# A change to a kernel

A Trainium2 kernel in raw Bass. Each change is traced through the code before it is run; then its result is given, and at the end why.

## The inputs

From the reference program:

~~~python
D_MODEL = 1024
BATCH = 1
SEQ = 256
DEPTH = 2
DEC_BATCH = 8
DEC_SEQ = 16
PAST_LEN = 512
CHUNK = 64
N_A = max(1, DEPTH // 2)
N_B = DEPTH - N_A
EPS = 1e-6
D_FF = 2816
PLE_DIM = 256
SSM_EXPAND = 2
D_INNER = SSM_EXPAND * D_MODEL
SSM_HEAD_DIM = 64
SSM_HEADS = D_INNER // SSM_HEAD_DIM
SSM_GROUPS = 4
SSM_HPG = SSM_HEADS // SSM_GROUPS
D_STATE = 128
CONV_W = 4
GN = SSM_GROUPS * D_STATE
CONV_DIM = D_INNER + 2 * GN
IN_A = D_INNER + CONV_DIM + SSM_HEADS
SSD_CHUNK = CHUNK
MLA_HEADS = 16
Q_LORA = 512
KV_LORA = 256
QK_NOPE = 64
QK_ROPE = 32
V_HEAD = 64
ROPE_BASE = 10000.0
ATTN_SCALE = (QK_NOPE + QK_ROPE) ** -0.5
Q_BLOCK = 128
kernel_name = 'yoco_ssd_mla_macaron_stream_step'
~~~

The reference program's inputs, by name, type and shape:

~~~text
x_prompt: float32 [1, 256, 1024]
x_sample: float32 [8, 16, 1024]
p_prompt: float32 [2, 1, 256, 256]
p_sample: float32 [2, 8, 16, 256]
state_conv: float32 [1, 8, 3, 3072]
state_ssm: float32 [1, 8, 32, 64, 128]
cache_kv_latent: float32 [8, 512, 256]
cache_k_rope: float32 [8, 512, 32]
ln_ffn1: float32 [2, 1024]
w1_gate: float32 [2, 1024, 2816]
w1_up: float32 [2, 1024, 2816]
w1_down: float32 [2, 2816, 1024]
ln_mix: float32 [2, 1024]
ln_ffn2: float32 [2, 1024]
w2_gate: float32 [2, 1024, 2816]
w2_up: float32 [2, 1024, 2816]
w2_down: float32 [2, 2816, 1024]
ln_ple: float32 [2, 1024]
w_ple_in: float32 [2, 256, 1024]
w_ple_gate: float32 [2, 1024, 1024]
a_in_proj: float32 [1, 1024, 5152]
a_conv_w: float32 [1, 4, 3072]
a_conv_b: float32 [1, 3072]
a_dt_bias: float32 [1, 32]
a_A_log: float32 [1, 32]
a_D: float32 [1, 32]
a_norm: float32 [1, 2048]
a_out_proj: float32 [1, 2048, 1024]
ln_kv: float32 [1024]
w_kv_a: float32 [1024, 288]
kv_norm: float32 [256]
kr_norm: float32 [32]
w_kv_b: float32 [256, 2048]
k_norm: float32 [64]
b_w_dq: float32 [1, 1024, 512]
b_q_norm: float32 [1, 512]
b_w_q_b: float32 [1, 512, 1536]
b_qn_nope: float32 [1, 64]
b_qn_rope: float32 [1, 32]
b_w_o: float32 [1, 1024, 1024]
~~~

## The kernel

This version passes the check below. Parts that the changes do not touch are left out, as marked.

~~~python
import concourse.bass as bass
from concourse import mybir
from contextlib import ExitStack
import numpy as np
F32 = mybir.dt.float32
F32R = mybir.dt.float32r
ALU = mybir.AluOpType
ACT = mybir.ActivationFunctionType
AX = mybir.AxisListType
P = 128
D_MODEL = 1024
SEQ, STREAMS, STEPS = 256, 8, 16
TOK = SEQ + STREAMS * STEPS
TT = TOK // P
KD = D_MODEL // P
# ... lines 16 to 19 left out
HEADS, HD, GROUPS, N = 32, 64, 4, 128
# ... lines 21 to 25 left out
KEYS = PAST + STEPS
MH, NOPE, ROPE, VH = 16, 64, 32, 64
QD = NOPE + ROPE
Q_LORA, KV_LORA = 512, 256
SCALE = (NOPE + ROPE) ** -0.5
EPS = 1e-6
SLOTS = 4
# ... lines 33 to 37 left out
BASE, WIDTH = {}, []
# ... lines 39 to 44 left out
NORMS = 8
# ... lines 46 to 57 left out
def build(nc, T):
    ctx = ExitStack()
    with ctx:
        def sb(name, shape, dt=F32, c=ctx):
            return c.enter_context(nc.sbuf_tensor(name, shape, dt))
        def sem(name):
            return ctx.enter_context(nc.semaphore(name))
        h = sb("h", [P, KD, TOK])
        xh = sb("xh", [P, KD, TOK], F32R)
        xl = sb("xl", [P, KD, TOK], F32R)
# ... lines 68 to 74 stand in the diff
        rstd = sb("rstd", [P, 2, TOK])
        sqt = sb("sqt", [P, TOK])
        sqacc = sb("sqacc", [P, 2, TOK])
        rows = sb("rows", [P, 2, TT])
        pair = [ctx.enter_context(nc.psum_tensor(f"pair{i}", [P, 2, 512], F32)) for i in range(4)]
        bank = [pair[i // 2][:, i % 2, :] for i in range(8)]
# ... lines 81 to 124 left out
            S = sb("S", [P, STREAMS, 512], F32, ssd)
# ... lines 126 to 137 left out
        with ExitStack() as mla:
            lowA = sb("lowA", [P, 4096], F32, mla)
            lowB = sb("lowB", [P, 4096], F32, mla)
            lowC = sb("lowC", [P, 2048], F32, mla)
# ... lines 142 to 145 left out
            wkh = sb("wkh", [P, 2, MH * NOPE], F32R, mla)
# ... lines 147 to 150 left out
            cTh = sb("cTh", [P, 2, 2, KEYS], F32R, mla)
# ... lines 152 to 155 left out
            rsc = sb("rsc", [P, TT, 8], F32, mla)
# ... lines 157 to 161 left out
            sq5 = sb("sq5", [P, 2, 512], F32, mla)
            rsn = sb("rsn", [P, MH], F32, mla)
            kn = sb("kn", [P, 2, 8 * QD], F32, mla)
            Pb = sb("Pb", [P, 2, 640], F32, mla)
            gq = sb("gq", [P, 3], F32, mla)
            sm = sb("sm", [P, 96], F32, mla)
# ... lines 168 to 182 left out
        q_sin = knf[:, 1408:1536].rearrange("p (h d) -> p h d", h=4)
        PT = rstd
        gr = sq5[:, 1, 480:512]
        rsT = std
        rsT2 = sqt
# ... lines 188 to 195 stand in the diff
        kraw = sq5[:, :, :].rearrange("p a c -> p (a c)")[0:3 * ROPE, 0:KEYS]
        def q_stack(b):
            return (xh if b < STREAMS // 2 else xl)[:, 2 * (b % 4):2 * (b % 4) + 2, SEQ:TOK]
        def k_stack(b):
            return wkh[0:3 * ROPE, b % 2, 0:KEYS]
# ... lines 201 to 203 left out
        blk = sem("blk")
# ... lines 205 to 215 left out
        xl_ready = sem("xl_ready")
# ... lines 217 to 274 left out
        rt_ps = sem("rt_ps")
        rows_ready = sem("rows_ready")
# ... lines 277 to 280 left out
        cT_ready = sem("cT_ready")
# ... lines 282 to 297 left out
        rs_ev = sem("rs_ev")
        rs_st = sem("rs_st")
        rk_ld = [sem(f"rk_ld{i}") for i in range(2)]
        s_added = sem("s_added")
# ... lines 302 to 308 stand in the diff
        q_sum = sem("q_sum")
        q_std = sem("q_std")
        gq_ready = sem("gq_ready")
        qb_evac = sem("qb_evac")
# ... lines 313 to 315 left out
        w_ld = sem("w_ld")
# ... lines 317 to 346 left out
        MIX, PI, PG, KV, DQ, QB, WO = (BASE[x] for x in ("mix", "pi0", "pg0", "kv", "dq", "qb", "wo"))
# ... lines 348 to 350 left out
        EX_BANK = (0, 1, 4, 5)
# ... lines 352 to 354 left out
        CRED = SLOTS
        IN_BANK = (6, 7, 1, 2, 6, 7, 6, 7, 6, 7)
# ... lines 357 to 376 left out
        def tiles(t, w=P):
            return slice(t * w, (t + 1) * w)
        def bc(ap, shape, axis):
            return ap.unsqueeze(axis).broadcast_to(shape)
# ... lines 381 to 396 left out
        def _(sp):
            sp.dma_start(h[:, 0:4, :], T["x"][:, 0:4, :]).then_inc(x_ld[0], 16)
            sp.dma_start(gains[:, :, :], T["gains"]).then_inc(x_ld[0], 16)
            sp.dma_start(raw[:, 0, :], T["stream"][0]).then_inc(raw_loaded[0], 16)
            sp.dma_start(h[:, 4:8, :], T["x"][:, 4:8, :]).then_inc(x_ld[1], 16)
            for r in range(1, SLOTS):
                sp.dma_start(raw[:, r, :], T["stream"][r]).then_inc(raw_loaded[r], 16)
# ... lines 404 to 440 left out
        def _(pool):
            c = [KD]
            def step(ins):
                c[0] += 1
                ins.then_inc(sq_step, 1)
                pool.wait_ge(sq_step, c[0])
# ... lines 447 to 456 left out
            pool.memset(ones[:, :], 1.0).then_inc(filled, 1)
            pool.memset(xp[:, :, :], 0.0).then_inc(filled, 1)
            pool.dma_start(ident[:, :], T["ident"]).then_inc(const_ld, 16)
            for t, name in ((cstate, "cstate"), (cw, "cw"), (dcol, "dcol"), (ang, "ang"), (mask, "mask"),
                            (same, "same"), (ind, "ind"), (par, "par"), (dts, "dts")):
                pool.dma_start(t[:], T[name]).then_inc(const_ld, 16)
# ... lines 463 to 469 left out
            pool.wait_ge(blk, CRED + MIX)
            pool.dma_start(S[:, :, :], T["ssm"][0]).then_inc(s_ld, 16)
            pool.memset(Cm[:, :, :], 0.0).then_inc(filled, 1)
            for g in range(GROUPS):
# ... lines 474 to 485 left out
                pool.dma_start(T["ssm_p"][g], S1[:, :]).then_inc(s1_store, 16)
# ... lines 487 to 493 left out
                pool.dma_start(T["ssm_s"][g], S[:, :, :]).then_inc(s_store, 16)
                if g < GROUPS - 1:
                    pool.wait_ge(s_store, 16 * (g + 1))
                    pool.dma_start(S[:, :, :], T["ssm"][g + 1]).then_inc(s_ld, 16)
            c[0] += KD
            pool.wait_ge(cout_ready, KC)
            pool.dma_start(T["conv"], cout[:, :, :]).then_inc(out_st, 16)
# ... lines 501 to 504 left out
            pool.dma_start(praw, T["p"][0]).then_inc(p_ld, 16)
            pool.dma_start(kvg, T["kvg"]).then_inc(p_ld, 16)
            pool.dma_start(cosr[:], T["cos"]).then_inc(p_ld, 16)
            pool.dma_start(sinr[:], T["sin"]).then_inc(p_ld, 16)
            pool.memset(krow[:, :, :], 0.0).then_inc(filled, 1)
            squares(3)
            squares(4)
            pool.wait_ge(kv_done, TT)
            pool.dma_start(T["kvl"], ckv[:, :, :]).then_inc(out_st, 16)
# ... lines 514 to 520 stand in the diff
            pool.dma_start(wv[:], T["wv"]).then_inc(w_ld, 16)
            pool.wait_ge(gq_ready, 2)
            for e in range(4 * TT):
                t, H2, x, qr = e % TT, ROPE // 2, q_rope(e), q_rows(e)[:, :, NOPE:QD]
                xs_ = q_sin
                pool.wait_ge(qb_evac, e + 1)
# ... lines 527 to 531 left out
                pool.tensor_tensor(qr[:, :, H2:ROPE], qr[:, :, H2:ROPE], xs_[:, :, 0:H2], ALU.add).then_inc(q_rows_ready, 1)
            pool.wait_ge(out_st, 16 * 3)
            pool.wait_ge(cT_ready, 1)
            pool.dma_start(mk, T["mk"]).then_inc(mask_ld, 16)
            pool.dma_start(kr_rows, krT[NOPE:QD, SEQ:TOK]).then_inc(rope_ld, 16)
            pool.memset(Pb[:, :, KEYS:640], 0.0).then_inc(filled, 1)
            for b in range(STREAMS):
                if b >= 2:
                    pool.wait_ge(past_ps, 8 * (b - 1))
                pool.dma_start(cTb[:, b % 2, :, 0:PAST], T["cacheT"][b]).then_inc(c_ld[b % 2], 16)
# ... lines 542 to 545 left out
                elif b == 3:
                    pool.wait_ge(stack_hi, 2)
                    for x in (xh, xl):
                        for r in range(2):
                            pool.dma_start(x[ROPE * r:ROPE * r + ROPE, :, SEQ:TOK], x[NOPE:QD, :, SEQ:TOK]).then_inc(rope_ld, 16)
            for x in range(0, MH, MH // 4):
                pool.wait_ge(qk_ps, x + MH // 4)
                pool.dma_start(wkT[0:QD, x:x + MH // 4], T["wkT"][:, x:x + MH // 4]).then_inc(wkT_ld, 16)
            def past_keys(b):
                if b < 2:
                    pool.wait_ge(past_ps, 8 * (STREAMS - 1 + b))
                    pool.dma_start(cTb[:, b, :, 0:PAST], T["cacheT"][b]).then_inc(c_ld[b], 16)
                else:
                    pool.wait_ge(qc_ps, 8)
                    pool.wait_ge(past_lo, STREAMS + b)
                    pool.dma_start(craw, T["cacheT"][b]).then_inc(c_ld[b % 2], 16)
            def past_rope(b):
# ... lines 563 to 566 left out
                pool.dma_start(kraw[:, 0:PAST], T["krcT"][b]).then_inc(rope_ld, 16)
# ... lines 568 to 587 left out
            pool.dma_start(praw, T["p"][1]).then_inc(p_ld, 16)
            squares(7)
            for k in range(KD):
                pool.wait_ge(h_new, 8 * NORMS + k + 1)
                pool.dma_start(T["y"][:, k, :], h[:, k, :]).then_inc(out_st, 16)
            pool.wait_ge(out_st, 16 * (3 + KD))
        @block.scalar
        def _(act):
            A = nc.scalar.activation
            c = [0]
            def step(ins):
                c[0] += 1
                ins.then_inc(act_chain, 1)
                act.wait_ge(act_chain, c[0])
            def hi_split(n, i=0):
                if n >= NBLK:
                    return
                r = n % SLOTS
                act.wait_ge(raw_loaded[r], i * 16 + 16 * (n // SLOTS + 1))
                act.wait_ge(blk, i * SLOTS + (n + 1))
                w = WIDTH[n]
                A(whi[:, r, 0:w], raw[:, r, 0:w], ACT.Copy).then_inc(hi_ready, 1)
            def norm_std(m):
                act.preload_act_table(ACT.Sqrt)
                act.wait_ge(ms_ready, m + (m < 5))
                A(std[:, :], bank[NORM_BANK[m]][:, 0:TOK], ACT.Sqrt, bias=EPS, scale=1.0 / D_MODEL).then_inc(std_ready, 1)
# ... lines 614 to 684 left out
            def in_proj(g, b):
# ... lines 686 to 691 left out
                if b < 6:
# ... lines 693 to 695 left out
                    A(cy[:, s, 0:CW], xp[:, s, 0:CW], ACT.Identity, bias=cw[:, ch, CONV_W:CONV_W + 1],
                      scale=cw[:, ch, 0:1]).then_inc(c0_ready, 1)
# ... lines 698 to 810 left out
            A(rows[:, 0, :], bank[5][:, 0:TT], ACT.Sqrt, bias=EPS, scale=1.0 / D_INNER).then_inc(y_std, 1)
            hi_split(n + 3)
            act.wait_ge(y_sum_ps, 2)
            A(rstd[:, 0, :], bank[5][:, 0:TOK], ACT.Copy).then_inc(y_std, 1)
# ... lines 815 to 832 left out
            act.wait_ge(blk, CRED + PG + KD)
# ... lines 834 to 838 left out
            def token_std(m, x):
                act.wait_ge(rt_ps, x + 1)
                A(rows[:, x, :], bank[4][:, 0:TT], ACT.Sqrt, bias=EPS, scale=1.0 / D_MODEL).then_inc(row_std, 1)
            token_std(4, 0)
            norm_std(4)
            for t in range(TT):
                act.wait_ge(kvr_ready, t + 1)
                A(sq5[:, 0, 0:256], kvr[:, t, 0:256], ACT.Square, accum_out=rsc[:, t, 0:1])
                step(A(sq5[:, 0, 256:288], kvr[:, t, 256:288], ACT.Square, accum_out=rsc[:, t, 1:2]))
                A(rsc[:, t, 2:3], rsc[:, t, 0:1], ACT.Sqrt, bias=EPS, scale=1.0 / KV_LORA)
                A(rsc[:, t, 3:4], rsc[:, t, 1:2], ACT.Sqrt, bias=EPS, scale=1.0 / ROPE).then_inc(kv_std, 1)
            gate_up(2)
            act.wait_ge(cT_ps, 1)
            for k in range(2):
# ... lines 853 to 878 stand in the diff
                src = bank[6 + e % 2][0:QD, :].rearrange("p (h t) -> p h t", h=4)
                if t < 2:
                    A(Qp[0:QD, 4 * cg:4 * cg + 4, tiles(t)], src, ACT.Copy, scale=gq[0:QD, 2:3]).then_inc(q_kept, 1)
                else:
                    A(Qs[0:QD, :, 4 * cg:4 * cg + 4, :],
                      bank[6 + e % 2][0:QD, :].rearrange("p (h b q) -> p b h q", h=4, q=STEPS),
                      ACT.Copy, scale=gq[0:QD, 2:3]).then_inc(q_kept, 1)
            act.wait_ge(gq_ready, 1)
            for cg in range(4):
# ... lines 888 to 893 stand in the diff
                        q_square(0)
                    if t < 2:
                        q_square(e + 1)
                    o = 24 * (e % 2)
                    act.wait_ge(q_sum, e + 1)
                    A(sm[:, o + 8:o + 12], sm[:, o:o + 4], ACT.Sqrt, bias=EPS, scale=1.0 / NOPE)
                    A(sm[:, o + 12:o + 16], sm[:, o + 4:o + 8], ACT.Sqrt, bias=EPS, scale=1.0 / ROPE).then_inc(q_std, 1)
# ... lines 901 to 904 left out
            def key_square(w):
# ... lines 906 to 909 left out
                A(sq5[:, w % 2, :], bank[EX_BANK[w % 4]][:, :], ACT.Square).then_inc(key_sq, 1)
# ... lines 911 to 920 left out
            for w in range(ITEMS):
                if w + 1 < ITEMS:
                    key_square(w + 1)
                o = 48 + 24 * (w % 2)
                act.wait_ge(key_sum, w + 1)
# ... lines 926 to 932 stand in the diff
                act.wait_ge(vp_ps, v + 1)
                A(Vp[:, v // 2, 512 * (v % 2):512 * (v % 2) + 512], bank[6 + v % 2][:, :], ACT.Copy).then_inc(vp_ev, 1)
            def past_split(b):
                act.wait_ge(c_ld[b % 2], 16 * (b // 2 + 1))
                A(cTh[:, b % 2, :, 0:PAST], cTb[:, b % 2, :, 0:PAST], ACT.Copy).then_inc(past_hi, 1)
            def past_square(w):
# ... lines 939 to 943 left out
                A(kn[:, w % 2, 0:512], bank[w % 2][:, :], ACT.Square).then_inc(past_sq, 1)
            def p_exp(x):
# ... lines 946 to 948 left out
                A(Pb[:, s, 128:384], Pb[:, s, 128:384], ACT.Exp, bias=sm[:, o + 3:o + 4], scale=SCALE,
                  accum_out=sm[:, o + 5:o + 6]).then_inc(p_exp_ready, 1)
# ... lines 951 to 955 left out
            def p_turned(x):
                act.wait_ge(pt_ps, x + 1)
                A(PT[:, x % 2, :], bank[2 if x % 2 else 6][:, 0:384], ACT.Copy).then_inc(pt_ev, 1)
# ... lines 959 to 962 left out
            def keys_split(b):
# ... lines 964 to 968 left out
                A(cTh[:, s, :, PAST:KEYS], cT[:, :, SEQ + STEPS * b:SEQ + STEPS * b + STEPS], ACT.Copy).then_inc(past_hi, 1)
            value_evac(3)
            past_split(1)
            for y in range(MH // 2):
# ... lines 973 to 976 left out
                if y == 0:
                    A(rsT2[0:MH, P:2 * P], bank[2][0:MH, 384:512], ACT.Copy).then_inc(rs_ev, 1)
# ... lines 979 to 984 left out
                else:
# ... lines 986 to 988 left out
                    A(rsT2[0:6 * MH, 0:P], bank[2][0:6 * MH, 3 * P:4 * P], ACT.Copy).then_inc(rs_ev, 1)
                past_square(8 * y + 5)
                act.wait_ge(po_ps, 2 * y + 2)
                A(xh[:, y, 0:SEQ], bank[7 if y % 2 else 3][:, 0:SEQ], ACT.Copy).then_inc(oh_ready, 1)
# ... lines 993 to 995 left out
                if y in (1, 2):
                    z = (xh, xl)[y - 1]
                    act.wait_ge(q_kept, 12)
                    A(z[NOPE:QD, :, SEQ:TOK], Qs[NOPE:QD, 4 * y - 4:4 * y, :, :].rearrange("p b h q -> p (b h q)").rearrange(
                        "p (k c) -> p k c", k=KD), ACT.Copy).then_inc(stack_hi, 1)
                past_square(8 * y + 7)
                if y == MH // 2 - 2:
                    act.wait_ge(past_sum, 48)
                    A(ksq[:, :, 0:6], ksq[:, :, 0:6], ACT.Sqrt, bias=EPS, scale=1.0 / NOPE).then_inc(past_std, 1)
            def rope_split(b):
# ... lines 1006 to 1008 left out
                A(k_stack(b), kraw, ACT.Copy).then_inc(stack_hi, 1)
            act.wait_ge(past_sum, 8 * STREAMS)
            A(ksq[:, :, 6:8], ksq[:, :, 6:8], ACT.Sqrt, bias=EPS, scale=1.0 / NOPE).then_inc(past_std, 1)
# ... lines 1012 to 1020 left out
            def s_exp(u):
                s, o = u % 2, 64 + 8 * (u % 2)
                act.wait_ge(s_max_ready, u + 1)
                A(Pb[:, s, 0:KEYS], Pb[:, s, 0:KEYS], ACT.Exp, bias=sm[:, o + 2:o + 3], scale=SCALE,
                  accum_out=sm[:, o + 4:o + 5]).then_inc(s_exp_ready, 1)
# ... lines 1026 to 1076 left out
        def _(dve):
            V = nc.vector
            c = [0]
            def step(ins):
                c[0] += 1
                ins.then_inc(dve_chain, 1)
                dve.wait_ge(dve_chain, c[0])
            def lo_split(n, i=0):
                if n >= NBLK:
                    return
                r, w = n % SLOTS, WIDTH[n]
                dve.wait_ge(hi_ready, i * SLOTS + (n + 1))
                V.tensor_tensor(wlo[:, r, 0:w], raw[:, r, 0:w], whi[:, r, 0:w].bitcast(F32),
                                ALU.subtract).then_inc(lo_ready, 1)
# ... lines 1091 to 1185 left out
            def evac(g, b):
                n, s = in_block(g, b), b % 2
                dve.wait_ge(blk, CRED + n + 1)
                src = bank[IN_BANK[b]]
# ... lines 1190 to 1328 left out
            def residual(b):
# ... lines 1330 to 1332 left out
                if b < 3:
                    dve.wait_ge(f_evac, 8 * (GROUPS - 1) + 2 * b + 2)
                    src = facc[:, two, :]
                else:
                    dve.wait_ge(blk, CRED + out_block(GROUPS - 1, b) + 1)
                    src = f_pair(GROUPS - 1, b)
# ... lines 1339 to 1403 left out
            V.tensor_tensor(std[:, :].rearrange("p (t l) -> p t l", t=TT), bc(ident[:, :], (P, TT, P), 1),
                            bc(rows[:, 0, :], (P, TT, P), 2), ALU.mult).then_inc(y_rstd, 1)
# ... lines 1406 to 1443 left out
            def token_rows(x):
                dve.wait_ge(row_std, x + 1)
                V.reciprocal(rows[:, x, :], rows[:, x, :]).then_inc(rows_ready, 1)
                dve.wait_ge(rows_ready, x + 1)
            token_rows(0)
            dve.wait_ge(blk, CRED + KV + 3)
# ... lines 1450 to 1455 left out
            for t in range(TT):
# ... lines 1457 to 1461 left out
                step(V.scalar_tensor_tensor(out=x, in0=kvr[:, t, 256:288], scalar=rsc[:, t, 5:6], in1=kvg[:, 256:288],
                                            op0=ALU.mult, op1=ALU.mult))
                kr = krow[:, t, NOPE:QD]
                V.tensor_tensor(krot[:, t, 1, :], x, sinr[:, t, :], ALU.mult)
                step(V.tensor_tensor(kr, x, cosr[:, t, :], ALU.mult))
                V.tensor_tensor(kr[:, 0:H2], kr[:, 0:H2], krot[:, t, 1, H2:ROPE], ALU.subtract)
# ... lines 1468 to 1490 stand in the diff
                v = sq5[:, e % 2, 0:384].rearrange("p (h d) -> p h d", h=4)
                V.reduce_sum(sm[:, o:o + 4], v[:, :, 0:NOPE], axis=AX.X)
                V.reduce_sum(sm[:, o + 4:o + 8], v[:, :, NOPE:QD], axis=AX.X).then_inc(q_sum, 1)
            for cg in range(4):
# ... lines 1495 to 1500 stand in the diff
                    if e == 0:
                        q_sums(0)
                    if t < 2:
                        q_sums(e + 1)
                    dve.wait_ge(q_std, e + 1)
                    step(V.reciprocal(sm[:, o + 16:o + 24], sm[:, o + 8:o + 16]))
                    if e >= 3:
                        dve.wait_ge(q_turn_ps, e - 2)
                    if e >= 2:
# ... lines 1510 to 1518 stand in the diff
                o = 48 + 24 * (w % 2)
                dve.wait_ge(key_sq, w + 1)
                V.reduce_sum(sm[:, o:o + 8], sq5[:, w % 2, :].rearrange("p (h d) -> p h d", h=8), axis=AX.X).then_inc(key_sum, 1)
            key_sums(0)
            for w in range(ITEMS):
# ... lines 1524 to 1527 left out
                if w >= 4:
                    V.reciprocal(rsn[:, 8 * (w - 4):8 * (w - 4) + 8], sm[:, o + 8:o + 16]).then_inc(key_rows_ready, 1)
# ... lines 1530 to 1535 left out
                src = bank[EX_BANK[w % 4]][:, :].rearrange("p (h d) -> p h d", h=8)
                kv_ = kn[:, w % 2, :].rearrange("p (h d) -> p h d", h=8)
                V.tensor_copy(kv_[:, :, NOPE:QD], bc(krow[:, w // 2, NOPE:QD], (P, 8, ROPE), 1))
                V.tensor_tensor(kv_[:, :, 0:NOPE], src, bc(sm[:, o + 16:o + 24], (P, 8, NOPE), 2), ALU.mult).then_inc(key_rows_ready, 1)
            def key_weights(k):
                dve.wait_ge(wk_hi, k + 1)
                V.tensor_tensor(wkl[:, k, :], wk[:, k, :], wkh[:, k, :].bitcast(F32), ALU.subtract).then_inc(wk_lo, 1)
            def past_split(b):
                dve.wait_ge(past_hi, b + 1)
                V.tensor_tensor(cTl[:, b % 2, :, 0:PAST], cTb[:, b % 2, :, 0:PAST], cTh[:, b % 2, :, 0:PAST].bitcast(F32),
                                ALU.subtract).then_inc(past_lo, 1)
            def past_sums(w):
                b, st, g = w // 8, w // 2 % 4, w % 2
                dve.wait_ge(past_sq, w + 1)
                V.reduce_sum(ksq[:, st, b, 8 * g:8 * g + 8], kn[:, w % 2, 0:512].rearrange("p (h d) -> p h d", h=8),
                             axis=AX.X).then_inc(past_sum, 1)
            def p_max(x):
# ... lines 1553 to 1556 left out
                V.tensor_tensor(Pb[:, s, 0:384], bank[4 + s][:, 0:384], mk, ALU.add).then_inc(p_masked, 1)
# ... lines 1558 to 1560 left out
                V.tensor_scalar(sm[:, o + 2:o + 4], sm[:, o:o + 2], -SCALE, None, ALU.mult).then_inc(p_max_ready, 1)
# ... lines 1562 to 1565 left out
            def p_norm(x):
# ... lines 1567 to 1570 left out
                V.tensor_scalar(Pb[:, s, 128:384], Pb[:, s, 128:384], sm[:, o + 7:o + 8], None, ALU.mult).then_inc(p_ready, 1)
# ... lines 1572 to 1576 left out
            def keys_split(b):
# ... lines 1578 to 1582 left out
                V.tensor_tensor(cTl[:, s, :, PAST:KEYS], cT[:, :, new], cTh[:, s, :, PAST:KEYS].bitcast(F32),
                                ALU.subtract).then_inc(past_lo, 1)
            past_split(1)
            for y in range(MH // 2):
                more = y + 1 < MH // 2
                for i in range(8):
# ... lines 1589 to 1595 left out
                    if i == 5:
# ... lines 1597 to 1599 left out
                        V.tensor_tensor(xl[:, y, 0:SEQ], bank[7 if y % 2 else 3][:, 0:SEQ], xh[:, y, 0:SEQ].bitcast(F32),
                                        ALU.subtract).then_inc(ol_ready, 1)
# ... lines 1602 to 1605 left out
                    if y in (3, 4) and i == 0:
                        z, b0 = ((xh, 0), (xl, 4))[y - 3]
                        dve.wait_ge(rope_ld, 80)
                        V.tensor_tensor(z[NOPE:QD, :, SEQ:TOK],
                                        Qs[NOPE:QD, b0:b0 + 4, :, :].rearrange("p b h q -> p (b h q)").rearrange(
                                            "p (k c) -> p k c", k=KD), z[NOPE:QD, :, SEQ:TOK].bitcast(F32),
                                        ALU.subtract).then_inc(stack_lo, 1)
# ... lines 1613 to 1684 left out
        def _(pe):
            M = nc.tensor.matmul
            def product(out, r, k0, k1, mh_, ml_, first, last):
                for k in range(k0, k1):
                    ws = slice(k * P, (k + 1) * P)
                    M(out, whi[:, r, ws], mh_(k), start=first and k == k0, stop=False)
                    M(out, whi[:, r, ws], ml_(k), start=False, stop=False)
                    ins = M(out, wlo[:, r, ws], mh_(k), start=False, stop=last and k == k1 - 1)
                return ins
            def row_product(out, r, w0, w, xh_, xl_, first, last):
                M(out, xh_, whi[:, r, w0:w0 + w], start=first, stop=False)
                M(out, xh_, wlo[:, r, w0:w0 + w], start=False, stop=False)
                return M(out, xl_, whi[:, r, w0:w0 + w], start=False, stop=last)
            def weights(n, i=0):
                pe.wait_ge(lo_ready, i * SLOTS + (n + 1))
# ... lines 1700 to 1702 left out
            X = (lambda k: xh[:, k, :], lambda k: xl[:, k, :])
# ... lines 1704 to 1839 left out
            def first_states(g):
                pe.wait_ge(xw_ready, 3 * g + 1)
                M(bank[4][:, :], Brow[:, 0, :], xw[:, 0, :], start=True, stop=True).then_inc(state_ps, 1)
# ... lines 1843 to 1851 left out
                M(bank[5][:, :], Brow[:, 1, :], xw[:, 1, :], start=True, stop=True).then_inc(state_ps, 1)
            def old_state(g):
                pe.wait_ge(s1_ready, 2 * g + 1)
                M(bank[4][:, :], BC[:, 1, tiles(1)], S1[:, :], start=True, stop=True).then_inc(y_old_ps, 1)
# ... lines 1856 to 1929 left out
            M(bank[5][:, 0:TOK], ones[:, :], std[:, :], start=True, stop=True).then_inc(y_sum_ps, 1)
            pe.wait_ge(y_std, 2)
            sample_states(GROUPS - 1, 1)
            out_proj(GROUPS - 1, 1)
            out_proj(GROUPS - 1, 2)
            out_proj(GROUPS - 1, 3)
            pe.wait_ge(f_evac, 8 * GROUPS - 3)
# ... lines 1937 to 1947 stand in the diff
            for b in range(3):
                weights(KV + b)
                for kk in range(WIDTH[KV + b] // 288):
                    pe.wait_ge(kxl_ready, k + 1)
                    for t in range(TT):
                        ins = row_product(bank[KV_BANK[t]][:, 0:288], (KV + b) % SLOTS, 288 * kk, 288, kxh[:, k, tiles(t)],
# ... lines 1954 to 1960 stand in the diff
            for t in range(TT):
                for k in range(2):
                    nc.tensor.transpose(bank[5 + k][:, tiles(t)], ckv[:, t, tiles(k)], ident[:, :])
# ... lines 1964 to 1988 stand in the diff
                    pe.wait_ge(q_kept, e - 1)
                for hh in range(4):
                    ins = nc.tensor.transpose(bank[6 + e % 2][0:QD, tiles(hh)], q_rows(e)[:, hh, :], ident[:, :])
                ins.then_inc(q_turn_ps, 1)
            for cg in range(4):
                if cg >= 2:
                    pe.wait_ge(qb_evac, 3 * (cg - 1))
                for b in range(2):
                    n = QB + 2 * cg + b
                    weights(n)
                    for kk in range(2):
                        k = 2 * b + kk
# ... lines 2001 to 2010 stand in the diff
                        q_transpose(3 * cg - 2)
            q_transpose(8)
            def expand(w):
                t, g = divmod(w, 2)
                if w >= 4:
                    pe.wait_ge(key_rows_ready, w - 3)
# ... lines 2017 to 2023 stand in the diff
            for e in range(9, 12):
                q_transpose(e)
            pe.wait_ge(qb_evac, 12)
            expand(2)
# ... lines 2028 to 2044 left out
            def p_scores(x):
# ... lines 2046 to 2049 left out
                M(out[:, 128:384], Qp[0:QD, x, 128:256], Kp[0:QD, x, 0:256], start=True, stop=True).then_inc(qk_ps, 1)
# ... lines 2051 to 2078 left out
            for y in range(MH // 2):
# ... lines 2080 to 2084 left out
                if y == 0:
                    nc.tensor.transpose(bank[2][0:MH, 384:512], rsn[:, :], ident[:, :]).then_inc(rs_turn_ps, 1)
# ... lines 2087 to 2190 left out
            for b in range(6):
# ... lines 2192 to 2198 left out
                ins.then_inc(blk, 1)
# ... lines 2200 to 2202 left out
            for k in range(KD):
                for b in (6, 7):
                    ins = product(bank[2 + b % 4][:, 0:TOK], (WO + b) % SLOTS, k, k + 1, *X, k == 0, k == KD - 1)
                    if b == 6 and k == KD - 1:
                        ins.then_inc(blk, 1)
                if k < KD - 1:
                    ins.then_inc(wo_ps, 1)
            ins.then_inc(blk, 1)
# ... lines 2211 to 2213 left out
def tile_blocks(w, cols=P):
    k, m = w.shape
    return w.reshape(k // P, P, m // cols, cols).transpose(2, 1, 0, 3).reshape(m // cols, P, -1)
def kernel(**inp):
    import concourse.bacc as bacc
    from concourse.bass_utils import run_bass_kernel_spmd
    A = {k: np.asarray(v) for k, v in inp.items()}
    f32 = np.float32
    stream = np.zeros((NBLK, P, 1024), f32)
    def put(stage, blocks, first=0):
        b0 = BASE[stage] + first
        for j, w in enumerate(blocks):
            stream[b0 + j, :, :w.shape[-1]] = w
# ... lines 2227 to 2237 left out
    for g in range(GROUPS):
# ... lines 2239 to 2242 left out
        for b in range(4):
            put("mix", o[b:b + 1], 1 + MIX_ORDER.index(("out", g, b)))
    for l in range(2):
        o = tile_blocks(A["w_ple_in"][l])
        put(f"pi{l}", o.reshape(2, 4, P, 256).transpose(0, 2, 1, 3).reshape(2, P, 1024))
        put(f"pg{l}", tile_blocks(A["w_ple_gate"][l]))
    def row_blocks(w, per):
# ... lines 2250 to 2256 stand in the diff
    def feat(x):
        return np.ascontiguousarray(x.reshape(x.shape[0], -1, P).transpose(2, 1, 0))
    def both(a, b):
        return np.concatenate([a.reshape(SEQ, -1), b.reshape(TOK - SEQ, -1)])
    def col(v):
        return v.reshape(-1, P).T
    def every(v):
        return np.ascontiguousarray(np.broadcast_to(v, (P,) + v.shape))
# ... lines 2265 to 2271 stand in the diff
    arr["cw"] = np.concatenate([A["a_conv_w"][0], A["a_conv_b"]], 0).reshape(CONV_W + 1, KC, P).transpose(2, 1, 0)
    arr["dcol"] = col(np.repeat(A["a_D"][0], HD))
    arr["ang"] = col(A["a_norm"][0])
    row, cl = np.arange(P)[:, None], np.arange(P)[None, :]
    tri, blk16 = (row <= cl), (row // STEPS == cl // STEPS)
    arr["mask"] = np.stack([tri, tri, tri & blk16], 1).astype(f32)
    arr["same"] = blk16.astype(f32)
    arr["ind"] = (row // STEPS == np.arange(STREAMS)[None, :]).astype(f32)
    arr["par"] = (row // STEPS % 2 == np.arange(2)[None, :]).astype(f32)
    arr["dts"] = every(np.stack([A["a_dt_bias"][0], A["a_A_log"][0]], 0))
    arr["ssm"] = A["state_ssm"][0].reshape(STREAMS, GROUPS, 512, N).transpose(1, 3, 0, 2)
    arr["kvg"] = every(np.concatenate([A["kv_norm"], A["kr_norm"]]))
    inv = f32(10000.0) ** (-np.arange(ROPE // 2, dtype=f32) / f32(ROPE // 2))
    pos = np.concatenate([np.arange(SEQ), np.tile(PAST + np.arange(STEPS), STREAMS)]).astype(f32)
# ... lines 2286 to 2292 stand in the diff
    wkv = A["w_kv_b"].reshape(2, P, MH, NOPE + VH)
    arr["wk"] = wkv[..., :NOPE].transpose(1, 0, 2, 3).reshape(P, 2, -1)
    arr["wv"] = wkv[..., NOPE:].transpose(1, 0, 2, 3).reshape(P, 2, -1)
    arr["wkT"] = np.zeros((QD, MH, KV_LORA), f32)
    arr["wkT"][:NOPE] = A["w_kv_b"].reshape(KV_LORA, MH, NOPE + VH)[..., :NOPE].transpose(2, 1, 0)
# ... lines 2298 to 2302 left out
    arr["krcT"] = np.tile(A["cache_k_rope"].transpose(0, 2, 1), (1, 3, 1))
# ... lines 2304 to 2306 left out
    T = {}
    sent = {}
    for name, a in arr.items():
        sent[f"in_{name}"] = np.ascontiguousarray(a)
        T[name] = nc.dram_tensor(f"in_{name}", a.shape, F32, kind="ExternalInput").ap()
    for name, shape in outs.items():
        T[name] = nc.dram_tensor(f"out_{name}", shape, F32, kind="ExternalOutput").ap()
# ... lines 2314 to 2327 left out
    return tuple(np.ascontiguousarray(o) for o in outs_)
~~~

## The check

Each version is built for the chip and then run in the instruction-level simulator with its race detector on. The run must end, and the outputs must be finite and agree with the reference within bounds. A version can fail by a data race, a semaphore race, a deadlock, NaN or inf, wrong values, a read of memory that it has not written, or a refusal by the build. The simulator fills memory that was never written with NaN and refuses most reads of bytes that still belong to an earlier tile.

## Change 1, to the kernel above

~~~diff
--- before.py
+++ after.py
@@ -68,7 +68,7 @@
         raw = sb("raw", [P, SLOTS, 1024])
         whi = sb("whi", [P, SLOTS, 1024], F32R)
         wlo = sb("wlo", [P, SLOTS, 1024], F32R)
-        gains = sb("gains", [P, NORMS + 1, KD])
+        gains = sb("gains", [P, NORMS + 2, KD])
         ident = sb("ident", [P, P])
         ones = sb("ones", [P, P])
         std = sb("std", [P, TOK])
@@ -188,8 +188,9 @@
         ksq = sqacc[:, :, :].rearrange("p a t -> p (a t)")[:, 0:STREAMS * 4 * MH].rearrange(
             "p (s b h) -> p s b h", b=STREAMS, s=4)
         vnew = ckv[:, 0:2, :]
-        cqr = lowC[:, 0:TT * Q_LORA].rearrange("p (t c) -> p t c", t=TT)
-        qgr = Pb[:, 0, 0:Q_LORA]
+        cqs = lowC[:, 0:4 * TOK].rearrange("p (j t) -> p j t", j=4)
+        cqh = cTh[:, :, :, :].rearrange("p a k t -> p (a k t)")[:, 0:4 * TOK].rearrange("p (j t) -> p j t", j=4)
+        cql = wkh[:, :, :].rearrange("p k c -> p (k c)")[:, 0:4 * TOK].rearrange("p (j t) -> p j t", j=4)
         mk = ckv[:, 0:2, :].rearrange("p a c -> p (a c)")[:, 0:TOK]
         praw = cTb[:, 0, :, 0:TOK]
         kvg = kn[:, 0, 0:KV_LORA + ROPE]
@@ -302,7 +303,8 @@
         cq_ready = sem("cq_ready")
         cq_std = sem("cq_std")
         cqn_ready = sem("cqn_ready")
-        cq_turn_ps = sem("cq_turn_ps")
+        cq_sq = sem("cq_sq")
+        cq_ms = sem("cq_ms")
         cq_hi = sem("cq_hi")
         cq_lo = sem("cq_lo")
         q_sq = sem("q_sq")
@@ -514,7 +516,6 @@
             pool.dma_start(T["kr"], krow[:, :, NOPE:QD]).then_inc(out_st, 16)
             squares(5)
             pool.wait_ge(blk, CRED + DQ)
-            pool.dma_start(qgr, T["qgr"]).then_inc(w_ld, 16)
             pool.dma_start(gr, T["gr"]).then_inc(w_ld, 16)
             pool.dma_start(gq[:, 0:2], T["gq"]).then_inc(w_ld, 16)
             pool.dma_start(wk[:], T["wk"]).then_inc(w_ld, 16)
@@ -853,26 +854,18 @@
                 A(cT[:, k, :], bank[5 + k][:, 0:TOK], ACT.Copy)
             A(krT[0:QD, :], bank[4][0:QD, 0:TOK], ACT.Copy).then_inc(cT_ready, 1)
             down(2, 5)
-            for b in range(4):
-                hi_split(DQ + b + 3)
-            token_std(5, 1)
-            act.wait_ge(rows_ready, 2)
-            for t in range(TT):
-                if t < TT - 1:
-                    act.wait_ge(cq_ready, t + 1)
-                else:
-                    act.wait_ge(blk, CRED + DQ + 4)
-                step(A(sq5[:, 0, :], bank[t][:, :], ACT.Square, scale=rows[:, 1, t:t + 1], accum_out=rsc[:, t, 0:1]))
-                A(rsc[:, t, 2:3], rsc[:, t, 0:1], ACT.Sqrt, bias=EPS, scale=1.0 / Q_LORA).then_inc(cq_std, 1)
-            act.wait_ge(cq_turn_ps, 1)
-            for k in range(4):
-                A(xh[:, k, :], bank[4 + k][:, 0:TOK], ACT.Copy).then_inc(cq_hi, 1)
+            for j in range(4):
+                hi_split(DQ + j + 3)
+                act.wait_ge(blk, CRED + DQ + j + 1)
+                A(cqh[:, j, :], bank[4 + j][:, 0:TOK], ACT.Copy, scale=gains[:, NORMS + 1, j:j + 1]).then_inc(cq_hi, 1)
+                A(cqs[:, j, :], bank[4 + j][:, 0:TOK], ACT.Square).then_inc(cq_sq, 1)
             def q_square(e):
                 cg, t = divmod(e, TT)
                 act.wait_ge(blk, CRED + QB + 2 * cg + 2)
                 if e >= 2:
                     act.wait_ge(q_sum, e - 1)
-                A(sq5[:, e % 2, 0:384], bank[3 * (cg % 2) + t][:, 0:384], ACT.Square).then_inc(q_sq, 1)
+                A(sq5[:, e % 2, 0:384], bank[3 * (cg % 2) + t][:, 0:384], ACT.Square,
+                  scale=rows[:, 0, t:t + 1]).then_inc(q_sq, 1)
             def q_evac(e):
                 cg, t = divmod(e, TT)
                 act.wait_ge(q_turn_ps, e + 1)
@@ -888,6 +881,10 @@
                 for b in range(2):
                     if QB + 2 * cg + b + 3 < WO:
                         hi_split(QB + 2 * cg + b + 3)
+                    if cg == 0 and b == 0:
+                        act.wait_ge(cq_ms, 1)
+                        A(rows[:, 0, :], rows[:, 1, :], ACT.Sqrt).then_inc(cq_std, 1)
+                        act.wait_ge(cqn_ready, 1)
                 for t in range(TT):
                     e = 3 * cg + t
                     if e == 0:
@@ -926,7 +923,7 @@
                 A(sm[:, o + 8:o + 16], sm[:, o:o + 8], ACT.Sqrt, bias=EPS, scale=1.0 / NOPE).then_inc(key_std, 1)
                 if 1 <= w <= 4:
                     key_evac(w - 1)
-            act.wait_ge(w_ld, 16 * 5)
+            act.wait_ge(w_ld, 16 * 4)
             def key_weights(k):
                 A(wkh[:, k, :], wk[:, k, :], ACT.Copy).then_inc(wk_hi, 1)
             def value_evac(v):
@@ -1468,23 +1465,23 @@
                 V.tensor_tensor(kr[:, H2:ROPE], kr[:, H2:ROPE], krot[:, t, 1, 0:H2], ALU.add).then_inc(kv_done, 1)
             gate_up(2, 4)
             down(2, 5)
-            for b in range(4):
-                lo_split(DQ + b + 3)
-            token_rows(1)
-            dve.wait_ge(w_ld, 16 * 5)
-            for t in range(TT):
-                dve.wait_ge(cq_std, t + 1)
-                step(V.reciprocal(rsc[:, t, 4:5], rsc[:, t, 2:3]))
-                step(V.tensor_tensor(rsc[:, t, 4:5], rsc[:, t, 4:5], rows[:, 1, t:t + 1], ALU.mult))
-                V.scalar_tensor_tensor(out=cqr[:, t, :], in0=bank[t][:, :], scalar=rsc[:, t, 4:5], in1=qgr,
-                                       op0=ALU.mult, op1=ALU.mult).then_inc(cqn_ready, 1)
+            for j in range(4):
+                lo_split(DQ + j + 3)
+                dve.wait_ge(cq_hi, j + 1)
+                V.scalar_tensor_tensor(out=cql[:, j, :], in0=bank[4 + j][:, 0:TOK], scalar=gains[:, NORMS + 1, j:j + 1],
+                                       in1=cqh[:, j, :].bitcast(F32), op0=ALU.mult, op1=ALU.subtract).then_inc(cq_lo, 1)
+                if j:
+                    dve.wait_ge(cq_sq, j + 1)
+                    ins = V.tensor_tensor(cqs[:, 0, :], cqs[:, 0, :], cqs[:, j, :], ALU.add)
+                    if j < 3:
+                        step(ins)
+                    else:
+                        ins.then_inc(cq_ready, 1)
+            dve.wait_ge(w_ld, 16 * 4)
             V.tensor_tensor(gq[:, 2:3], gq[:, 0:1], gq[:, 1:2], ALU.mult).then_inc(gq_ready, 1)
             V.tensor_tensor(cosr[:], cosr[:], bc(gr, (P, TT, ROPE), 1), ALU.mult)
             V.tensor_tensor(sinr[:], sinr[:], bc(gr, (P, TT, ROPE), 1), ALU.mult).then_inc(gq_ready, 1)
             dve.wait_ge(gq_ready, 2)
-            for k in range(4):
-                dve.wait_ge(cq_hi, k + 1)
-                V.tensor_tensor(xl[:, k, :], bank[4 + k][:, 0:TOK], xh[:, k, :].bitcast(F32), ALU.subtract).then_inc(cq_lo, 1)
             def q_sums(e):
                 o = 24 * (e % 2)
                 dve.wait_ge(q_sq, e + 1)
@@ -1495,6 +1492,14 @@
                 for b in range(2):
                     if QB + 2 * cg + b + 3 < WO:
                         lo_split(QB + 2 * cg + b + 3)
+                    if cg == 0 and b == 0:
+                        dve.wait_ge(rt_ps, 2)
+                        step(V.tensor_scalar(rows[:, 1, :], bank[7][:, 0:TT], EPS / D_MODEL, EPS * EPS, ALU.mult, ALU.add))
+                        V.scalar_tensor_tensor(out=rows[:, 1, :], in0=bank[7][:, TT:2 * TT], scalar=1.0 / Q_LORA,
+                                               in1=rows[:, 1, :], op0=ALU.mult, op1=ALU.add).then_inc(cq_ms, 1)
+                        dve.wait_ge(cq_std, 1)
+                        V.reciprocal(rows[:, 0, :], rows[:, 0, :]).then_inc(cqn_ready, 1)
+                        dve.wait_ge(cqn_ready, 1)
                 for t in range(TT):
                     e, s = 3 * cg + t, (3 * cg + t) % 2
                     o = 24 * s
@@ -1510,9 +1515,11 @@
                         dve.wait_ge(q_rows_ready, e - 1)
                     src = bank[3 * (cg % 2) + t][:, 0:384].rearrange("p (h d) -> p h d", h=4)
                     q, x = q_rows(e), q_rope(e)
-                    V.tensor_tensor(x, src[:, :, NOPE:QD], bc(sm[:, o + 20:o + 24], (P, 4, ROPE), 2), ALU.mult)
-                    V.tensor_tensor(q[:, :, 0:NOPE], src[:, :, 0:NOPE], bc(sm[:, o + 16:o + 20], (P, 4, NOPE), 2),
-                                    ALU.mult).then_inc(qb_evac, 1)
+                    V.scalar_tensor_tensor(out=x, in0=src[:, :, NOPE:QD], scalar=rows[:, 0, t:t + 1],
+                                           in1=bc(sm[:, o + 20:o + 24], (P, 4, ROPE), 2), op0=ALU.mult, op1=ALU.mult)
+                    V.scalar_tensor_tensor(out=q[:, :, 0:NOPE], in0=src[:, :, 0:NOPE], scalar=rows[:, 0, t:t + 1],
+                                           in1=bc(sm[:, o + 16:o + 20], (P, 4, NOPE), 2), op0=ALU.mult,
+                                           op1=ALU.mult).then_inc(qb_evac, 1)
                     if t == 2 and e + 1 < 12:
                         q_sums(e + 1)
             def key_sums(w):
@@ -1937,11 +1944,11 @@
             gate_up(1, 2)
             down(1, 3)
             ple_pe(0, 3)
-            def token_rows(m):
+            def token_rows(m, out):
                 pe.wait_ge(sq_done, m + 1)
                 for t in range(TT):
-                    ins = M(bank[4][:, t:t + 1], sqacc[:, m % 2, tiles(t)], ones[:, 0:1], start=True, stop=True)
-                ins.then_inc(rt_ps, 1)
+                    ins = M(out[:, t:t + 1], sqacc[:, m % 2, tiles(t)], ones[:, 0:1], start=True, stop=True)
+                return ins
             pe.wait_ge(pin_ready, 8)
             pe.wait_ge(pg_evac, 5)
             k = 0
@@ -1954,7 +1961,7 @@
                                           kxl[:, k, tiles(t)], k == 0, k == KD - 1)
                     k += 1
                 ins.then_inc(blk, 1)
-            token_rows(4)
+            token_rows(4, bank[4]).then_inc(rt_ps, 1)
             norm_sum(4)
             gate_up(2, 4)
             pe.wait_ge(kv_done, TT)
@@ -1964,25 +1971,20 @@
                 ins = nc.tensor.transpose(bank[4][0:QD, tiles(t)], krow[:, t, :], ident[:, :])
             ins.then_inc(cT_ps, 1)
             down(2, 5)
-            for b in range(4):
-                weights(DQ + b)
-                pe.wait_ge(xl_ready, 40 + 2 * b + 2)
+            pe.wait_ge(cT_ready, 1)
+            for j in range(4):
+                weights(DQ + j)
+                for k in range(KD):
+                    if j == 0:
+                        pe.wait_ge(xl_ready, 40 + k + 1)
+                    ins = product(bank[4 + j][:, 0:TOK], (DQ + j) % SLOTS, k, k + 1, *X, k == 0, k == KD - 1)
+                ins.then_inc(blk, 1)
+            def compressed_rows():
+                pe.wait_ge(cq_ready, 1)
+                token_rows(5, bank[7])
                 for t in range(TT):
-                    for kk in range(2):
-                        k = 2 * b + kk
-                        ins = row_product(bank[t][:, :], (DQ + b) % SLOTS, 512 * kk, 512, xh[:, k, tiles(t)],
-                                          xl[:, k, tiles(t)], k == 0, k == KD - 1)
-                    if b == 3 and t < TT - 1:
-                        ins.then_inc(cq_ready, 1)
-                ins.then_inc(blk, 1)
-                if b == 2:
-                    pe.wait_ge(cT_ready, 1)
-                    token_rows(5)
-            for t in range(TT):
-                pe.wait_ge(cqn_ready, t + 1)
-                for k in range(4):
-                    ins = nc.tensor.transpose(bank[4 + k][:, tiles(t)], cqr[:, t, tiles(k)], ident[:, :])
-            ins.then_inc(cq_turn_ps, 1)
+                    ins = M(bank[7][:, TT + t:TT + t + 1], cqs[:, 0, tiles(t)], ones[:, 0:1], start=True, stop=True)
+                ins.then_inc(rt_ps, 1)
             def q_transpose(e):
                 pe.wait_ge(q_rows_ready, e + 1)
                 if e >= 2:
@@ -2001,10 +2003,12 @@
                         if cg == 0:
                             pe.wait_ge(cq_lo, k + 1)
                         for t in range(TT):
-                            ins = row_product(bank[3 * (cg % 2) + t][:, 0:384], n % SLOTS, 384 * kk, 384, xh[:, k, tiles(t)],
-                                              xl[:, k, tiles(t)], k == 0, k == 3)
+                            ins = row_product(bank[3 * (cg % 2) + t][:, 0:384], n % SLOTS, 384 * kk, 384, cqh[:, k, tiles(t)],
+                                              cql[:, k, tiles(t)], k == 0, k == 3)
                     ins.then_inc(blk, 1)
-                    if b == 0 and cg >= 2:
+                    if b == 0 and cg == 0:
+                        compressed_rows()
+                    elif b == 0 and cg >= 2:
                         q_transpose(3 * cg - 4)
                     elif b == 1 and cg:
                         q_transpose(3 * cg - 3)
@@ -2017,7 +2021,7 @@
                 for k in range(2):
                     ins = M(bank[EX_BANK[w % 4]][:, :], cT[:, k, tiles(t)], wk[:, k, 512 * g:512 * g + 512], start=k == 0, stop=k == 1)
                 ins.then_inc(ex_ps, 1)
-            pe.wait_ge(w_ld, 16 * 5)
+            pe.wait_ge(w_ld, 16 * 4)
             pe.wait_ge(qb_evac, 9)
             expand(0)
             expand(1)
@@ -2250,7 +2254,7 @@
         k = w.reshape(KD if w.shape[0] == D_MODEL else w.shape[0] // P, P, -1)
         return [k[i:i + per].transpose(1, 0, 2).reshape(P, -1) for i in range(0, k.shape[0], per)]
     put("kv", row_blocks(A["w_kv_a"], 3))
-    put("dq", row_blocks(A["b_w_dq"][0], 2))
+    put("dq", tile_blocks(A["b_w_dq"][0]))
     for cg in range(4):
         put("qb", row_blocks(np.ascontiguousarray(A["b_w_q_b"][0][:, 384 * cg:384 * cg + 384]), 2), 2 * cg)
     put("wo", tile_blocks(A["b_w_o"][0]))
@@ -2265,7 +2269,7 @@
     arr = {"stream": stream, "x": feat(both(A["x_prompt"], A["x_sample"]))}
     arr["p"] = np.stack([feat(both(A["p_prompt"][l], A["p_sample"][l])) for l in range(2)])
     norm_gains = [A["ln_ffn1"][0], A["ln_mix"][0], A["ln_ffn2"][0], A["ln_ple"][0], A["ln_ffn1"][1], A["ln_mix"][1],
-                  A["ln_ffn2"][1], A["ln_ple"][1], A["ln_kv"]]
+                  A["ln_ffn2"][1], A["ln_ple"][1], A["ln_kv"], np.concatenate([A["b_q_norm"][0], np.ones(D_MODEL - Q_LORA, f32)])]
     arr["gains"] = np.stack([col(v) for v in norm_gains], 1)
     arr["ident"] = np.eye(P, dtype=f32)
     arr["cstate"] = A["state_conv"][0].reshape(STREAMS, 3, KC, P).transpose(3, 2, 0, 1).reshape(P, KC, STREAMS * 3)
@@ -2286,7 +2290,6 @@
     ang_ = pos[:, None] * inv[None, :]
     arr["cos"] = np.tile(np.cos(ang_).astype(f32), 2).reshape(TT, P, -1).transpose(1, 0, 2)
     arr["sin"] = np.tile(np.sin(ang_).astype(f32), 2).reshape(TT, P, -1).transpose(1, 0, 2)
-    arr["qgr"] = every(A["b_q_norm"][0])
     arr["gr"] = every(A["b_qn_rope"][0])
     pad = np.ones(P - NOPE, f32)
     arr["gq"] = np.stack([np.concatenate([A["b_qn_nope"][0], pad]), np.concatenate([A["k_norm"], pad])], 1)
~~~

### Trace

1. The hunks in order.
   - `gains` grows to `NORMS + 2` rows.
   - `cqr` and `qgr` go. `cqs` (lowC), `cqh` (cTh) and `cql` (wkh) arrive.
   - `cq_turn_ps` is replaced by `cq_sq` and `cq_ms`.
   - Pool drops the `qgr` DMA.
   - ACT evacuates DQ from banks 4..7, and `q_square` gains a scale.
   - ACT adds a Sqrt of `rows` inside cg 0, b 0. The `w_ld` waits become 64.
   - DVE builds `cql`, sums the squares, forms the row scale from bank 7, and evacuates q with `scalar_tensor_tensor`.
   - PE: `token_rows(m, out)`, DQ in feature layout, `compressed_rows`, and QB reading `cqh`/`cql`.
   - Host: dq becomes `tile_blocks`, a tenth gain vector is added, and `qgr` is removed.

2. Gains. `norm_gains` had 9 vectors and now has 10. Each `col` of 1024 values is [128,8], so the stack is [128,10,8], equal to the tile with NORMS = 8. Index 9, columns 0..3, holds `b_q_norm`. The load is the old DMA on `x_ld[0]`, and blk DQ+1 lies far behind the products that need the loaded x. SBUF growth is 32 bytes per partition, and no total can be formed from the printed lines.

3. View bounds. Each view needs 4*384 = 1536 elements. lowC has 2048, cTh has 2*2*528 = 2112, and wkh has 2*1024 = 2048. `cqh` and `cql` are F32R as the split products need, while `cqs` and `ones` are F32.

4. Weights. `tile_blocks` of [1024,512] gives 4 blocks of [128,1024], the same count and width as `row_blocks(…, 2)`. In `product`, slice k*128 is the k-th row tile against `xh[:, k, :]`, and the output is [128,384] in bank 4+j (1536 bytes, one bank). The k = 0 wait is `xl_ready` 41 and the last is 48, matching norm 5 after five norms of 8.

5. Are banks 4..7 free when DQ starts? Bank 4 held krT and banks 5 and 6 held cT. ACT copies 5 and 6 and then 4, incrementing `cT_ready`, and PE waits for 1. For bank 7 and the banks of down(2,5), norm 5 needs the new h, so `xl_ready` 48 follows their evacuation. No norm bank is read for m = 5, because `ms_ready` skips that norm.

6. Weight slots. ACT at j = 0 runs `hi_split(DQ+3)`, which waits blk DQ+4 = CRED+DQ, already met. At j = 1 `hi_split(DQ+4)` waits for block DQ. At j = 3 it prepares QB+2 after block DQ+2. DVE follows with `lo_split`. PE needs lo of DQ+3 at j = 3, made at DVE j = 0, and lo of QB, made at j = 1. No cycle.

7. Evacuation, j = 0. After blk CRED+DQ+1, ACT writes `cqh[0]` with `cq_hi` 1, then squares bank 4 with `cq_sq` 1. DVE waits `cq_hi` 1 and reads bank 4. Nothing orders the DVE read against the ACT Square, and the same holds at j = 3 for bank 7. These are two reads of unchanged bytes on two engines. The Trainium skill's PSUM page says even read against read on one bank and quadrant raises a collision on the chip. As a data race in the ordinary sense there is no write in the pair, so values do not depend on order. Whether the simulator reports this pair is not shown. The place stays open as a risk.

8. Sum of squares. j = 1 waits `cq_sq` 2 and adds into `cqs[0]`, with `step` before the next add. j = 2 does the same. j = 3 waits 4 and increments `cq_ready`. So `cq_ready` follows all four ACT squares and, on DVE's strict queue, all four `cql` reads.

9. `compressed_rows` waits `cq_ready` 1 and `sq_done` 6, then writes bank 7 columns 0..2 from sqacc row 1 and 3..5 from `cqs[0]`. Each column is a single start/stop product, so clearing accumulate bits over the bank harms no open sum. `squares(7)` and the `ksq` view touch sqacc only much later. `rt_ps` goes from 1 (KV) to 2, and DVE waits for 2.

10. Can this part deadlock? PE increments blk for QB before `compressed_rows`. DVE reaches the `rt_ps` wait after `w_ld` 64 and `lo_split(QB+3)`. The latter needs ACT's `hi_split(QB+3)`, gated by block DQ+3, already done. Pool's four DMAs (gr, gq, wk, wv) give 64, gated by blk CRED+DQ. DVE sends `cq_ms`, ACT sends `cq_std`, DVE sends `cqn_ready` 1, and both proceed. No edge leads back to PE.

11. Formula. With unnormalised c, the wanted scale is 1/sqrt(mean(c²) + EPS*(sum h²/1024 + EPS)). The code forms sum*EPS/1024 + EPS², adds sumsq/512, and takes root and reciprocal. They agree. ACT squares s*q', so sm holds the norms of s*q', and DVE multiplies q' by `rows[:,0,t]` and the reciprocal. The gain enters through `cqh` and `cql` once each. Correct.

12. `rows[:,0,:]` earlier served the KV rows, whose DVE use precedes on the same queue. ACT's overwrite waits `cq_ms`, issued later by DVE. The first `q_square` follows `cqn_ready`. Each new `scalar_tensor_tensor` has one PSUM tensor, one SBUF tensor and a [P,1] scalar or, for `rows[:, 1, :]`, the number `1.0 / Q_LORA`, which is legal.

13. Bank reuse. cg = 0 writes banks 0..2, freed before `xl_ready` 48. cg = 1 writes banks 3..5 after `compressed_rows`, hence after all reads of 4 and 5. `q_transpose(0)` uses bank 6 later still. `q_transpose(1)` uses bank 7 after `q_rows_ready` 2, which depends on DVE having consumed the bank 7 sums.

14. Could an alias overwrite `cqh` or `cql`? ACT's `key_weights` into wkh and `past_split` into cTh follow its q loop, where `q_square(11)` waits blk CRED+QB+8, all QB products done. Earlier PE readers of cTh, wkh or lowC are behind blk DQ+1. Further aliases lie in omitted lines and cannot be tested.

15. `gr` sits in `sq5[:,1,480:512]`. `q_square` writes only columns 0..383, so it survives. The `w_ld` waits of 80 all became 64 on ACT, DVE and PE.

16. Weighing. Counts, formula, layout and slot order close. The riskiest new access is the Square of bank 4+j beside the DVE read. No write is in the pair, and PE's rewrite is held by `pe.wait_ge(cq_ready, 1)`. A checker treating concurrent reads as a bank conflict would fail it as B. The forecast leans to a pass with that as the main doubt.

Verdict before the run: it passes the check (chance of passing: 66 in 100).

### Result

The version failed with a data race.

~~~text
PsumBankConflict: PSUM bank conflict (core 0): DVE READ(pair2) and the earlier Activation READ(pair2) both use PSUM bank 4, partitions 0-31, and nothing orders them: the earlier instruction is Activation instruction #833 and engine DVE is only synchronized with Activation instructions through #832.
Prior Instruction I-2161 : ACT Activation out=[dt.float32@lowC_set:[[2048, 128], [1, 384]]] in=[dt.float32@pair2_set:[[1024, 128], [1, 384]], 0, 1, 0] func=ActivationFunctionType.Square  update:S[cq_sq]++1
Current Instruction I-4750 : DVE TensorScalarPtr wait:S[cq_hi]>=1 out=[dt.float32r@wkh_set:[[2048, 128], [1, 384]]] in=[dt.float32@pair2_set:[[1024, 128], [1, 384]], dt.float32@gains_set+72:[[80, 128], [1, 1]], dt.float32@cTh_set:[[2112, 128], [1, 384]]] op0=AluOpType.mult reverse0=False op1=AluOpType.subtract reverse1=False apply_transpose=False is_tensor_scalar_addr=False is_scalar_tensor_tensor=True is_tensor_tensor_scan=False negate_second_output=False  update:S[cq_lo]++1
~~~

## Trying a fix

Step 7 found this pair: Activation #833 is the `Square` of bank 4 at j = 0, and DVE's `cq_hi` wait covers only #832, the `Copy`. DVE must wait for `cq_sq` j + 1 before reading bank 4+j; moving its later wait up supplies that for all four banks.

~~~diff
--- before.py
+++ after.py
@@ -1469,8 +1469,8 @@
                 lo_split(DQ + j + 3)
                 dve.wait_ge(cq_hi, j + 1)
+                dve.wait_ge(cq_sq, j + 1)
                 V.scalar_tensor_tensor(out=cql[:, j, :], in0=bank[4 + j][:, 0:TOK], scalar=gains[:, NORMS + 1, j:j + 1],
                                        in1=cqh[:, j, :].bitcast(F32), op0=ALU.mult, op1=ALU.subtract).then_inc(cq_lo, 1)
                 if j:
-                    dve.wait_ge(cq_sq, j + 1)
                     ins = V.tensor_tensor(cqs[:, 0, :], cqs[:, 0, :], cqs[:, j, :], ALU.add)
                     if j < 3:
~~~

Each DVE read of bank 4+j now follows ACT's `Square` of that bank, including j = 0, and the sums remain covered. ACT's `Square` needs nothing from the waiting DVE instruction, so no cycle arises. Later q reads are already ordered through `q_sq`, `q_sum` and `q_std`. The remaining risk is a second fault in an alias or semaphore count resting on left-out lines, which the early stop may have hidden. Chance of passing: 82 in 100.

The patched version passed the check.

The pass confirms the cure: DVE's read of each bank 4+j now follows ACT's `Square`, and the patched version was not run on a chip. It gives up only the overlap of these two reads, which was the fault itself. `dve.wait_ge(cq_hi, j + 1)` stays, although `cq_sq` at j + 1 already implies that Copy on ACT's in-order queue. The second fault feared from left-out lines did not appear.

## Why change 1 failed

The deciding rule, in the message and in the Trainium skill's PSUM page, is that two engines on one bank and quadrant must be ordered, reads against reads included. Before the change `step(A(sq5[:, 0, :], bank[t]...` and `dve.wait_ge(cq_std, t + 1)` protected the squared banks, and banks 4..7 had one ACT `Copy` each beside DVE's subtract.

A chip would be harmed if the reads overlap: the page measured `PSUM_COLLISION` and wrong data for ScalarE-read with VectorE-read.

The trace in hindsight. Step 7 found the exact pair, then weakened it: "As a data race in the ordinary sense there is no write in the pair, so values do not depend on order." That does not hold on a chip: the PSUM page cited in the sentence before says that colliding reads mostly get wrong data.

Step 16 says truly that "No write is in the pair", but it again took this as a ground for leaning to a pass, although it named the pair as the main doubt.

Step 8's claim that `cq_ready` follows all four squares is right, but for these banks it orders only PE's later writes after the reads, not the two reads against each other. The patched version orders the DVE read itself.

To carry over. When a change gives one PSUM bank two ACT reads and a DVE read, check that DVE's wait covers every ACT read meant to come before its own, and that ACT waits for DVE before any read meant to come after it. Two reads on different engines in one bank and quadrant need ordering just as a write does.
